# A change to a kernel

A Trainium2 kernel in raw Bass. Each change is traced through the code before it is run; then its result is given, and at the end why.

## The inputs

From the reference program:

~~~python
D_MODEL = 1024
BATCH = 1
SEQ = 1024
DEPTH = 1
HGRN_HEADS = 4
HGRN_DK = 128
HGRN_DV = 128
HGRN_WIDTH = HGRN_HEADS * HGRN_DK
CHUNK = 64
ATTN_HEADS = 8
ATTN_KV_HEADS = 2
ATTN_GROUP = ATTN_HEADS // ATTN_KV_HEADS
ATTN_HD = 64
ATTN_WIDTH = ATTN_HEADS * ATTN_HD
KV_WIDTH = ATTN_KV_HEADS * ATTN_HD
WINDOW = 128
BLOCK = 128
MIX_WIDTH = HGRN_HEADS * HGRN_DV + ATTN_WIDTH
PROJ_WIDTH = 4 * HGRN_WIDTH + ATTN_WIDTH + 2 * KV_WIDTH
SPLITS = [HGRN_WIDTH, 2 * HGRN_WIDTH, 3 * HGRN_WIDTH, 4 * HGRN_WIDTH,
          4 * HGRN_WIDTH + ATTN_WIDTH, 4 * HGRN_WIDTH + ATTN_WIDTH + KV_WIDTH]
D_FF = -(-8 * D_MODEL // (3 * 256)) * 256
EPS = 1e-6
NEG_INF = -1e30
kernel_name = "hymba_hgrn2_swa_sink_block"
_drawn_inputs = setup_inputs
def setup_inputs(seed: int = 0) -> dict:
    key = jax.random.key(seed)
    ks = jax.random.split(key, 14)
    f32 = jnp.float32
    nrm = lambda k, shape, scale: jax.random.normal(k, shape, f32) * scale
    return {
        "x": jax.random.normal(ks[0], (BATCH, SEQ, D_MODEL), f32),
        "norm1_gain": 1.0 + nrm(ks[1], (DEPTH, D_MODEL), 0.02),
        "w_in": nrm(ks[2], (DEPTH, D_MODEL, PROJ_WIDTH), D_MODEL ** -0.5),
        "hgrn_lb_logits": nrm(ks[3], (DEPTH + 1, HGRN_WIDTH), 0.5),
        "hgrn_out_gain": 1.0 + nrm(ks[4], (DEPTH, HGRN_DV), 0.02),
        "q_norm_gain": 1.0 + nrm(ks[5], (DEPTH, ATTN_HD), 0.02),
        "k_norm_gain": 1.0 + nrm(ks[6], (DEPTH, ATTN_HD), 0.02),
        "attn_sinks": nrm(ks[7], (DEPTH, ATTN_HEADS), 0.5),
        "w_out": nrm(ks[8], (DEPTH, MIX_WIDTH, D_MODEL), MIX_WIDTH ** -0.5),
        "norm2_gain": 1.0 + nrm(ks[9], (DEPTH, D_MODEL), 0.02),
        "w_ffn_gate": nrm(ks[10], (DEPTH, D_MODEL, D_FF), D_MODEL ** -0.5),
        "w_ffn_up": nrm(ks[11], (DEPTH, D_MODEL, D_FF), D_MODEL ** -0.5),
        "w_ffn_down": nrm(ks[12], (DEPTH, D_FF, D_MODEL), D_FF ** -0.5),
    }
def setup_inputs(seed=0):
    import zlib
    import numpy as np
    out = dict(_drawn_inputs(seed))
    spreads = {}
    factors = {'norm1_gain': 4.031,
     'hgrn_out_gain': 6.507,
     'q_norm_gain': 8.0,
     'k_norm_gain': 8.0,
     'attn_sinks': 64.0,
     'norm2_gain': 12.306}
    for name, (base, spread) in spreads.items():
        noise = np.random.default_rng([zlib.crc32(name.encode()), seed]).standard_normal(out[name].shape)
        drawn = base * np.exp(spread * noise) if base else spread * noise
        out[name] = __import__('jax').numpy.asarray(drawn.astype(out[name].dtype))
    for name, factor in factors.items():
        out[name] = (out[name] * factor).astype(out[name].dtype)
    return out
~~~

## The kernel

This version passes the check below. Parts that the changes do not touch are left out, as marked.

~~~python
from contextlib import ExitStack
import concourse.bass as bass
from concourse import mybir
ALU = mybir.AluOpType
ACT = mybir.ActivationFunctionType
AX = mybir.AxisListType
F32 = mybir.dt.float32
F32R = mybir.dt.float32r
BF16 = mybir.dt.bfloat16
I8 = mybir.dt.int8
P = 128
D = 1024
T = 1024
KT = D // P
HALF = 512
NH = 4
NC = T // P
HD = 64
AH, KVH = 8, 2
GRP = AH // KVH
VW = (NH * P + KVH * HD) // 2
F = 2816
FT = F // P
EPS = 1e-6
TINY = 1e-18
NEG = -1e30
LEVELS = 7
KB = 1024
N_PROJ = 5 + 3 * NH
N_UNITS = N_PROJ + 9
V_FIRST = 6
LAG = 3
def schedule():
    def proj(tiles):
        return [("P", 2 * u + half, part) for u in tiles for half in range(2) for part in range(4)]
    def tile(hd, j):
        return 5 + 3 * hd + j
    def out(group):
        parts = (2, 2, 1)[group]
        return [("O", 16 * group + g, part) for g in range(16) for part in range(parts)]
    def weights_after(d):
        if d[0] == "P" and d[1] % 2 == 1 and d[2] == 3:
            return d[1] // 2 + 2
        if d[0] == "O" and d[1] < 32 and d[1] % 4 == 3 and d[2] == 1:
            return N_PROJ + d[1] // 4 + 2
        return N_UNITS
    def mix(dense, steps, lead=0):
        res, k, n = [], 0, len(dense) - lead
        for seen, d in enumerate(dense, 1):
            res.append(d)
            if weights_after(d) < N_UNITS:
                res.append(("W", weights_after(d)))
            while k < len(steps) and seen >= lead and k * n <= (seen - lead) * len(steps):
                res += steps[k]
                k += 1
        for s in steps[k:]:
            res += s
        return res
    order = [("W", 0), ("W", 1)]
    order += [("V", n, t) for n in range(2) for t in range(NC) if (n, t) >= (0, V_FIRST)]
    for u in range(5):
        order += mix(proj([u]), [[("AM", u - 1)], [("AN", u - 1)]] if u else [], lead=3)
        order += [("AS", u)]
    f0 = proj([tile(0, 0)])
    order += mix(f0[:4], [[("AM", 4)], [("AN", 4)]], lead=2)
    units = 2 * NC
    steps = []
    for i in range(units + LAG + 1):
        steps.append([s for s in (("PV", i - LAG - 1), ("TR", i - LAG), ("SC", i), ("SN", i - 1))
                      if 0 <= s[1] < units])
    order += mix(f0[4:] + proj([tile(0, 1), tile(0, 2)]), steps, lead=1)
    order += [("H1", 0)]
    order += mix(proj([tile(1, 0)]), [[("H2", 0)], [("KT", 0), ("KE", 0), ("LV", 0, 0)], [("LV", 0, 1)]], lead=2)
    for h in range(NH):
        last = h == NH - 1
        steps = []
        for lv in range(LEVELS + 1):
            steps.append([("LM", h, lv)] + ([("LV", h, lv + 2)] if lv + 2 < LEVELS else []))
        if h:
            steps[1] += [("OM", h - 1)]
            steps[2] += [("ON", h - 1)]
            if last:
                steps[3] += [("FD", 1), ("FD", 0), ("MS", 6)]
        if not last:
            order += mix(proj([tile(h + 1, 1), tile(h + 1, 2)]), steps)
            if h == NH - 2:
                order += [("MS", i) for i in range(4)]
            order += [("H1", h + 1)]
        else:
            order += mix(out_a[8:], steps)
            order += [("FD", 2), ("FD", 3), ("F", 0)]
        steps = [[("OC", h, c)] for c in range(NC)]
        if not last:
            steps[1] += [("H2", h + 1)]
            steps[2] += [("LV", h + 1, 0)]
            steps[4] += [("KT", h + 1)]
            steps += [[("OS", h), ("KE", h + 1), ("LV", h + 1, 1)]]
        else:
            steps += [[("OS", h)], [("OM", h)], [("ON", h)], [("MS", 7)]]
            steps[2] += [("F", 1)]
            steps[5] += [("F", 2)]
        if h < NH - 2:
            order += mix(proj([tile(h + 2, 0)]), steps)
        elif h == NH - 2:
            order += [("MS", 4), ("MS", 5)] + steps[0] + steps[1]
            out_a = out(0)
            order += mix(out_a[:8], steps[2:])
        else:
            order += mix(out(1), steps)
    order += [("FD", 4), ("FD", 5)] + [("O", 32 + g, 0) for g in range(2)]
    for m in range(KT):
        order += [("O", 34 + 2 * m + half, 0) for half in range(2) if m < KT - 1]
# ... lines 113 to 115 left out
def build(nc, xT, wv, wproj, wo_a, wo_b, wo_c, wg, wu, wd, gain1, gain2, lbl, ogain, qgain, kgain, sinks, yT):
    ctx = ExitStack()
    with ctx:
        used = {}
        def at(name, kb, shape, dt=F32):
            return nc.alloc_sbuf_tensor_at(name, shape, dt, offset=16640 + int(kb * KB))
        def sem(name):
            return ctx.enter_context(nc.semaphore(name))
        ones = at("ones", 0, [P, P])
        ident = at("ident", 0.5, [P, P])
# ... lines 126 to 129 left out
        S = at("S", 5.5, [P, 2, P])
# ... lines 131 to 136 left out
        eps = small[:, 51:52]
# ... lines 138 to 149 left out
        sq = at("sq", 71, [P, 4, T])
# ... lines 151 to 168 left out
        K = at("K", 147, [P, T])
        Q = at("Q", 151, [P, T])
        B = at("B", 155, [P, T])
        DD = [at("D0", 159, [P, T]), at("D1", 163, [P, T])]
        M = [at("M0", 167, [P, T]), at("M1", 171, [P, T])]
        A = at("A", 175, [P, T])
        X0 = at("X0", 179, [P, T])
        KDT = at("KDT", 183, [P, NC, P])
        rawf, rawq = at("rawf", 187, [P, T]), at("rawq", 191, [P, T])
        rawg = [at("rawg0", 195, [P, T]), at("rawg1", 199, [P, T])]
        rs = at("rs", 203, [P, T])
        def qi(hh):
            return rec[:, hh + 1, :] if hh < NH - 1 else X0[:, :]
        def on_tmp(hh):
            return (X0, X0, rawf, M[0])[hh]
        u2hi = at("u2hi", 39, [P, KT, T], F32R)
        u2lo = at("u2lo", 91, [P, KT, T], F32R)
        nsq = at("nsq", 79, [P, 2, T])
        nrs = at("nrs", 131, [P, T])
        hidhi = at("hidhi", 71, [P, 2, T], F32R)
        hidlo = at("hidlo", 79, [P, 2, T], F32R)
        gate = [at("gate01", 87, [P, 2, HALF]), at("gate23", 123, [P, 2, HALF])]
# ... lines 191 to 194 left out
        ps = ctx.enter_context(nc.psum_tensor("ps", [P, 8, HALF], F32))
# ... lines 196 to 201 left out
        s_pool0, s_setup = sem("pool_setup_step"), sem("setup_done")
        s_lb = sem("lb_step")
        s_lbact = sem("lb_exp")
        s_sq, s_ss, s_ln, s_rs = sem("n1_square"), sem("n1_sum"), sem("n1_ln"), sem("n1_rstd")
        s_uhi, s_ulo = sem("u_hi"), sem("u_lo")
        s_rt, s_rtok = sem("rstd_t"), sem("rstd_by_token")
        s_vmm, s_vev = sem("value_group"), sem("value_evac")
        s_pmm, s_pev = sem("proj_group"), sem("proj_evac")
        s_asq, s_ass, s_aln, s_ars, s_an = sem("an_sq"), sem("an_sum"), sem("an_ln"), sem("an_rstd"), sem("an_done")
        s_scm, s_masked, s_amx, s_anm, s_asn = (sem("scores"), sem("scores_masked"), sem("row_max"),
                                                sem("row_nmax"), sem("sink_arg"))
        s_exp, s_den, s_rden, s_prob = sem("att_exp"), sem("att_den"), sem("att_rden"), sem("probs")
        s_tr, s_pte0, s_pte1 = sem("probs_t"), sem("probs_t_prev_evac"), sem("probs_t_cur_evac")
        s_pv, s_attev = sem("att_out"), sem("att_out_evac")
        s_sig, s_kq, s_lnf, s_scan, s_gm = sem("sigmoids"), sem("k_and_q"), sem("log_f"), sem("decay_sums"), sem("swish_g")
# ... lines 217 to 219 left out
        s_oc, s_st, s_oev = sem("chunk_products"), sem("state"), sem("o_evac")
        s_osq, s_oss, s_oln, s_ors, s_on1, s_on = (sem("o_square"), sem("o_sum"), sem("o_ln"), sem("o_rstd"),
                                                   sem("o_normed"), sem("o_done"))
        s_mhi, s_mlo = sem("mix_hi"), sem("mix_lo")
        s_omm, s_oadd = sem("out_group"), sem("out_added")
        s_nsq, s_nss, s_nln, s_nrs = sem("n2_square"), sem("n2_sum"), sem("n2_ln"), sem("n2_rstd")
        s_u2hi, s_u2lo = sem("u2_hi"), sem("u2_lo")
        s_fraw = [sem(f"fraw{p}_in") for p in range(6)]
        s_fhi, s_flo = sem("ffn_w_hi"), sem("ffn_w_lo")
# ... lines 229 to 233 left out
        order = schedule()
        N_CONST = 6
        VP = KT * VW // 2
        def nk(i):
            return P if i < 2 else 2 * P
        def tr_count(i):
            return i + 1 if i < 2 else 2 * i
        def unit_used(u):
            return (s_pmm, 2 * (u + 1)) if u < N_PROJ else (s_omm, 4 * (u - N_PROJ + 1))
        def out_bank(g):
            return (2 * N_PROJ + g) % 3 if g < 32 else g % 2
        def ffn_bank(first, p, half):
            return ((3, 4), (5, 6), (0, 1), (2, 7))[p][half] if first else 2 * p + half
# ... lines 247 to 297 left out
        def _(pool):
            n0 = [0]
            def step0(ins):
                n0[0] += 1
                ins.then_inc(s_pool0, 1)
                pool.wait_ge(s_pool0, n0[0])
            step0(nc.gpsimd.memset(ones[:, :], 1.0))
            step0(nc.gpsimd.memset(eps, EPS))
            step0(nc.gpsimd.memset(ident[:, :], 0.0))
            step0(nc.gpsimd.affine_select(out=ident[:, :], in_=ident[:, :], compare_op=ALU.not_equal, fill=1.0,
                                          base=0, pattern=[[-1, P]], channel_multiplier=1))
            step0(nc.gpsimd.memset(blk[:, :], 0.0))
            step0(nc.gpsimd.memset(blk[0:HD, 0:HD], 1.0))
            step0(nc.gpsimd.memset(blk[HD:P, HD:P], 1.0))
            step0(nc.gpsimd.memset(wmask[:, :], 0.0))
# ... lines 313 to 317 left out
            for lv in range(LEVELS):
                L = 1 << lv
# ... lines 320 to 331 left out
            for step in order:
                if step[0] == "H1":
                    hh = step[1]
                    if hh == 0:
                        pool.wait_ge(s_attev, NC)
                        nc.gpsimd.memset(A[:, :], 0.0).then_inc(s_setup, 1)
                    pool.wait_ge(s_sig, 3 * hh + 3)
                    gv = rawg[hh % 2]
                    nc.gpsimd.tensor_tensor(gv[:, :], gv[:, :], DD[0][:, :], ALU.mult).then_inc(s_gm, 1)
# ... lines 341 to 347 left out
                elif step[0] == "LV":
                    _, hh, lv = step
                    L = 1 << lv
# ... lines 351 to 357 left out
                    mid = b4[:, :, L - 1:L].broadcast_to([P, T // (2 * L), 2 * L])
                    nc.gpsimd.tensor_tensor(DD[lv % 2][:, :].rearrange("p (b l) -> p b l", l=2 * L), b4, mid,
                                            ALU.subtract).then_inc(s_lvs, 1)
            pool.wait_ge(s_nrs, 1)
            with pool.Fori(0, FT // 2) as i:
                for j in range(2):
                    for half in range(2):
# ... lines 365 to 369 left out
        def _(act):
            nc.scalar.preload_act_table_set("natural_log_exp_and_others")
            act.wait_ge(s_g1, 16)
            for k in range(KT):
# ... lines 374 to 377 left out
                    nc.scalar.activation(vhi[0][:, k * VP:(k + 1) * VP], vraw[:, k * VP:(k + 1) * VP], ACT.Copy)\
                        .then_inc(s_vhi, 1)
                if k >= 4:
                    act.wait_ge(s_ss, 2 * (k - 3))
                nc.scalar.activation(sq[:, k % 4, :], x[:, k, :], ACT.Square).then_inc(s_sq, 1)
            act.wait_ge(s_pool0, 2)
            act.wait_ge(s_ss, 2 * KT)
            nc.scalar.activation(rs[:, :], ps[:, 6:8, :], ACT.Ln, scale=1.0 / D, bias=eps).then_inc(s_ln, 1)
            act.wait_ge(s_ln, 1)
            nc.scalar.activation(rs[:, :], rs[:, :], ACT.Exp, scale=-0.5).then_inc(s_rs, 1)
            for i in range(2):
                act.wait_ge(s_vraw[i], 32)
# ... lines 390 to 395 left out
            def value_out(g):
                n, t = g // NC, g % NC
                act.wait_ge(s_vmm, g + 1)
                nc.scalar.activation(v[:, t, n * VW:(n + 1) * VW], ps[:, g % 8, 0:VW], ACT.Copy,
                                     scale=rtok[:, t:t + 1]).then_inc(s_vev, 1)
            for g in range(V_FIRST):
                value_out(g)
            for step in order:
                kind = step[0]
# ... lines 405 to 456 left out
                elif kind == "H1":
                    hh = step[1]
                    act.wait_ge(s_pev, 2 * (5 + 3 * hh + 3))
                    if hh == 0:
                        act.wait_ge(s_attev, NC)
                    else:
                        act.wait_ge(s_lvm, 14 * hh)
                    nc.scalar.activation(rawf[:, :], rawf[:, :], ACT.Sigmoid).then_inc(s_sig, 1)
# ... lines 465 to 489 left out
                elif kind == "LV":
                    _, hh, lv = step
                    L = 1 << lv
# ... lines 493 to 516 left out
                elif kind == "MS":
                    i = step[1]
                    if i < 4:
                        act.wait_ge(s_pmm, 2 * N_PROJ)
                        dst, src = mhi0[:, i, :], att[:, i, :]
                    else:
                        act.wait_ge(s_on, i - 3)
# ... lines 524 to 527 left out
                elif kind == "N2":
                    m = step[1]
                    act.wait_ge(s_oadd, 32 + 2 * m + 2)
                    nc.scalar.activation(u2hi[:, m, :], h[:, m, :], ACT.Copy, scale=g2[:, m:m + 1])\
                        .then_inc(s_u2hi, 1)
                    if m >= 2:
                        act.wait_ge(s_nss, 2 * (m - 1))
                    nc.scalar.activation(nsq[:, m % 2, :], h[:, m, :], ACT.Square).then_inc(s_nsq, 1)
                    if m == KT - 1:
                        act.wait_ge(s_nss, 2 * KT)
                        for half in range(2):
                            nc.scalar.activation(nrs[:, half * HALF:(half + 1) * HALF], ps[:, (2, 7)[half], :], ACT.Ln,
                                                 scale=1.0 / D, bias=eps).then_inc(s_nln, 1)
                        act.wait_ge(s_nln, 2)
                        nc.scalar.activation(nrs[:, :], nrs[:, :], ACT.Exp, scale=-0.5).then_inc(s_nrs, 1)
                elif kind == "F":
                    p = step[1]
                    act.wait_ge(s_fraw[p], 16)
                    act.wait_ge(*((s_on, 3), (s_lmm, 64), (s_lmm, 64), (s_oc, 32), (s_on, 4), (s_omm, 48))[p])
                    nc.scalar.activation(fhi[p][:, :], fraw[p][:, :], ACT.Copy).then_inc(s_fhi, 1)
            def ffn(i, last):
                for j in range(2):
                    for half in range(2):
                        act.wait_ge(s_gsc, 4 * i + (2 * j + half + 1))
                        nc.scalar.activation(gate[j][:, half, :], gate[j][:, half, :], ACT.Silu).then_inc(s_silu, 1)
                    for half in range(2):
                        act.wait_ge(s_hid, 4 * i + (2 * j + half + 1))
                        nc.scalar.activation(hidhi[:, j, half * HALF:(half + 1) * HALF], hid[:, half, :], ACT.Copy)\
                            .then_inc(s_hhi, 1)
                    for p in () if last else (2 * j, 2 * j + 1):
                        act.wait_ge(s_fraw[p], 16 * i + 32)
                        act.wait_ge(s_fmm, 8 * i + (2 * p + 2))
                        nc.scalar.activation(fhi[p][:, :], fraw[p][:, :], ACT.Copy).then_inc(s_fhi, 1)
                for p in () if last else (4, 5):
                    act.wait_ge(s_fraw[p], 16 * i + 32)
                    act.wait_ge(s_dmm, 16 * i + 16)
                    nc.scalar.activation(fhi[p][:, :], fraw[p][:, :], ACT.Copy).then_inc(s_fhi, 1)
# ... lines 565 to 568 left out
        def _(pe):
            def three(out, whi_, wlo_, xhi_, xlo_, first, last):
                nc.tensor.matmul(out, whi_, xhi_, start=first, stop=False)
                nc.tensor.matmul(out, whi_, xlo_, start=False, stop=False)
                return nc.tensor.matmul(out, wlo_, xhi_, start=False, stop=last)
            def value_part(g, k):
                n, t = g // NC, g % NC
                tok, w = slice(t * P, (t + 1) * P), slice(k * VW, (k + 1) * VW)
                return three(ps[:, g % 8, 0:VW], uhi[:, k, tok], ulo[:, k, tok], vhi[n][:, w], vlo[n][:, w],
                             k == 0, k == KT - 1)
            pe.wait_ge(s_pool0, 2)
            for k in range(KT):
# ... lines 581 to 583 left out
                for g in range(V_FIRST):
                    mm = value_part(g, k)
                    if k == KT - 1:
                        mm.then_inc(s_vmm, 1)
                for q in (2 * k, 2 * k + 1) if k < 4 else ():
                    pe.wait_ge(s_sq, q + 1)
                    for half in range(2):
                        nc.tensor.matmul(ps[:, 6 + half, :], ones[:, :], sq[:, q % 4, half * HALF:(half + 1) * HALF],
                                         start=(q == 0), stop=(q == KT - 1)).then_inc(s_ss, 1)
                if k == 6:
                    pe.wait_ge(s_rs, 1)
                    pe.wait_ge(s_setup, 1)
                    for t in range(NC):
                        mm = nc.tensor.transpose(ps[:, 6 + t // 4, (t % 4) * P:(t % 4 + 1) * P],
                                                 rs[:, t * P:(t + 1) * P], ident[:, :])
                    mm.then_inc(s_rt, 1)
            for step in order:
                kind = step[0]
                if kind == "V":
                    _, n, t = step
                    g = n * NC + t
                    if g == V_FIRST:
                        pe.wait_ge(s_rtok, 1)
                    if g >= NC:
                        pe.wait_ge(s_vev, g - 7)
# ... lines 609 to 613 left out
                elif kind == "P":
                    _, g, part = step
                    u, half = g // 2, g % 2
                    if part == 0:
                        pe.wait_ge(*((s_vev, NC + g + 1) if g < 3 else (s_pev, g - 2)))
                        pe.wait_ge(s_wlo, u + 1)
                    for k in (2 * part, 2 * part + 1):
                        w = slice(k * P, (k + 1) * P)
                        t = slice(half * HALF, (half + 1) * HALF)
                        mm = three(ps[:, g % 3, :], whi[u % 2][:, w], wlo[u % 2][:, w], uhi[:, k, t],
                                   ulo[:, k, t], k == 0, k == KT - 1)
                    if part == 3:
                        mm.then_inc(s_pmm, 1)
                elif kind == "O":
                    _, g, part = step
# ... lines 629 to 650 left out
                elif kind == "AM":
                    i = step[1]
                    pe.wait_ge(s_asq, i + 1)
                    if i == 0:
                        pe.wait_ge(s_vev, 2 * NC)
                    else:
                        pe.wait_ge(s_aln, i)
                    for half in range(2):
# ... lines 659 to 743 left out
                elif kind == "OM":
                    hh = step[1]
                    pe.wait_ge(s_osq, hh + 1)
                    for half in range(2):
                        nc.tensor.matmul(ps[:, 5 + half, :], ones[:, :],
                                         on_tmp(hh)[:, half * HALF:(half + 1) * HALF],
                                         start=True, stop=True).then_inc(s_oss, 1)
                elif kind == "N2":
                    m = step[1]
                    pe.wait_ge(s_nsq, m + 1)
                    if m == 0:
                        pe.wait_ge(s_oadd, 32)
                        pe.wait_ge(s_st, NH * NC)
                    for half in range(2):
                        nc.tensor.matmul(ps[:, (2, 7)[half], :], ones[:, :], nsq[:, m % 2, half * HALF:(half + 1) * HALF],
                                         start=(m == 0), stop=(m == KT - 1)).then_inc(s_nss, 1)
                    pe.wait_ge(s_u2lo, m + 1)
                    for p in range(2):
                        if m == 0:
# ... lines 763 to 769 left out
            def ffn(i, first):
                for p in range(2 if first else 0, 4):
                    pe.wait_ge(s_flo, 6 * i + (p + 1))
                    for half in range(2):
                        t = slice(half * HALF, (half + 1) * HALF)
                        if first:
                            pe.wait_ge(*((s_oadd, 48) if p == 2 else (s_nln, half + 1)))
                        elif p < 2:
                            pe.wait_ge(s_dadd, 16 * i + (2 * p + half - 3))
                        else:
                            pe.wait_ge((s_gsc, s_hid)[p - 2], 4 * i + (half - 1))
                        for k in range(KT):
                            w = slice(k * P, (k + 1) * P)
                            mm = three(ps[:, ffn_bank(first, p, half), :], fhi[p][:, w], flo[p][:, w], u2hi[:, k, t],
                                       u2lo[:, k, t], k == 0, k == KT - 1)
                        mm.then_inc(s_fmm, 1)
                for q in range(4):
                    for j in range(2):
                        if q == 0:
                            pe.wait_ge(s_flo, 6 * i + (4 + j + 1))
                            pe.wait_ge(s_hlo, 4 * i + (2 * j + 2))
                        for b in range(4):
                            m, half = 2 * q + b // 2, b % 2
                            if j == 0 and q:
                                pe.wait_ge(s_dadd, 16 * i + (4 * (q - 1) + b + 1))
                            w = slice(m * P, (m + 1) * P)
                            t = slice(half * HALF, (half + 1) * HALF)
                            mm = three(ps[:, (3 if first else 0) + b, :], fhi[4 + j][:, w], flo[4 + j][:, w],
                                       hidhi[:, j, t], hidlo[:, j, t], j == 0, j == 1)
                            if j:
                                mm.then_inc(s_dmm, 1)
# ... lines 801 to 804 left out
        def _(dve):
            def ffn_weights_lo(p, n):
                dve.wait_ge(s_fhi, n)
                nc.vector.tensor_tensor(flo[p][:, :], fraw[p][:, :], fhi[p][:, :].bitcast(F32), ALU.subtract)\
                    .then_inc(s_flo, 1)
            def value_weights_lo(n, i):
                c = slice(i * VP, (i + 1) * VP)
                dve.wait_ge(s_vhi, 2 * n + i + 1)
                nc.vector.tensor_tensor(vlo[n][:, c], vraw[:, c], vhi[n][:, c].bitcast(F32), ALU.subtract)\
                    .then_inc(s_vlo, 1)
# ... lines 815 to 829 left out
            for step in order:
# ... lines 831 to 848 left out
                elif kind == "P" and step[2] == 3:
# ... lines 850 to 859 left out
                        dst = (rawf, rawq, rawg[hh % 2])[j][:, cols]
                        if j == 0 and hh:
                            dve.wait_ge(s_lnf, hh)
                    nc.vector.tensor_tensor(dst, ps[:, g % 3, :], rs[:, cols], ALU.mult).then_inc(s_pev, 1)
                elif kind == "O" and step[2] == (1, 1, 0)[step[1] // 16]:
                    g = step[1]
                    m, half = g % 16 // 2, g % 2
# ... lines 867 to 878 left out
                elif kind == "SC":
                    i = step[1]
                    r, g, n_keys = i % 3, i % 2, nk(i)
                    dve.wait_ge(s_scm, i + 1)
                    if i >= 3:
                        dve.wait_ge(s_tr, tr_count(i - 3))
                    sv = sc[:, r, :, 0:n_keys]
                    pv = ps[:, 3:5, :].rearrange("p b (j n) -> p (b j) n", j=2)[:, :, 0:n_keys]
# ... lines 887 to 912 left out
                    if i:
                        dve.wait_ge(s_pv, i)
                    nc.vector.tensor_copy(pT[:, 1, :], ps[:, 6, :]).then_inc(s_pte1, 1)
                elif kind == "H1":
                    hh = step[1]
                    dve.wait_ge(s_sig, 3 * hh + 1)
                    if hh:
                        dve.wait_ge(s_lmm, 16 * hh)
                    nc.vector.tensor_scalar(K[:, :], rawf[:, :], nomlb[:, hh:hh + 1], omlb[:, hh:hh + 1],
                                            ALU.mult, ALU.add).then_inc(s_kq, 1)
                    dve.wait_ge(s_sig, 3 * hh + 2)
                    nc.vector.scalar_tensor_tensor(Q[:, :], rawq[:, :], P ** -0.5, DD[1][:, :], ALU.mult, ALU.mult)\
                        .then_inc(s_kq, 1)
                    dve.wait_ge(s_lnf, hh + 1)
                    nc.vector.tensor_tensor_scan(B[:, :], scan_keep[:, :], B[:, :], 0.0, ALU.mult, ALU.add)\
                        .then_inc(s_scan, 1)
                elif kind == "H2":
# ... lines 930 to 938 left out
                elif kind == "LV":
                    _, hh, lv = step
                    L = 1 << lv
# ... lines 942 to 998 left out
            def ffn(i, first, last):
                for j in range(2):
                    for half in range(2):
                        dve.wait_ge(s_fmm, 8 * i + (4 * j + half + 1))
                        if first and not j and not half:
                            dve.wait_ge(s_nrs, 1)
                        nc.vector.tensor_tensor(gate[j][:, half, :], ps[:, ffn_bank(first, 2 * j, half), :],
                                                nrs[:, half * HALF:(half + 1) * HALF], ALU.mult).then_inc(s_gsc, 1)
                    for half in range(2):
                        r = 2 * j + half
                        dve.wait_ge(s_fmm, 8 * i + (4 * j + 2 + half + 1))
                        dve.wait_ge(s_gr, 4 * i + (r + 1))
                        nc.vector.tensor_tensor(hid[:, half, :], ps[:, ffn_bank(first, 2 * j + 1, half), :],
                                                gate[j][:, half, :], ALU.mult).then_inc(s_hid, 1)
                    for half in range(2):
                        r = 2 * j + half
                        dve.wait_ge(s_hhi, 4 * i + (r + 1))
                        t = slice(half * HALF, (half + 1) * HALF)
                        nc.vector.tensor_tensor(hidlo[:, j, t], hid[:, half, :], hidhi[:, j, t].bitcast(F32),
                                                ALU.subtract).then_inc(s_hlo, 1)
                    for p in () if last else (2 * j, 2 * j + 1):
                        ffn_weights_lo(p, 6 * i + (6 + p + 1))
                for g in range(16):
                    m, half = g // 2, g % 2
                    dve.wait_ge(s_dmm, 16 * i + (g + 1))
                    if not first:
                        dve.wait_ge(s_dadd, 16 * i + (-16 + g + 1))
                    hv = h[:, m, half * HALF:(half + 1) * HALF]
                    nc.vector.tensor_tensor(hv, ps[:, (3 if first else 0) + g % 4, :], hv, ALU.add)\
                        .then_inc(s_dadd, 1)
                for p in () if last else (4, 5):
                    ffn_weights_lo(p, 6 * i + (6 + p + 1))
# ... lines 1031 to 1034 left out
def kernel(x, norm1_gain, w_in, hgrn_lb_logits, hgrn_out_gain, q_norm_gain, k_norm_gain, attn_sinks, w_out,
# ... lines 1036 to 1039 left out
    def tiles(w):
        k, n = w.shape
        return w.reshape(k // P, P, n // P, P).transpose(2, 1, 0, 3).reshape(n // P, P, k)
# ... lines 1043 to 1058 left out
    def pairs(rows):
        k = rows.shape[0]
        return tiles(rows).reshape(4, 2, P, k).transpose(0, 2, 1, 3).reshape(4, P, 2 * k)
# ... lines 1062 to 1082 left out
    args = [nc.dram_tensor(n, a.shape, mybir.dt.from_np(a.dtype), kind="ExternalInput").ap()
            for n, a in arrays.items()]
    y = nc.dram_tensor("yT", (D, T), F32, kind="ExternalOutput").ap()
# ... lines 1086 to 1089 left out
~~~

## The check

Each version is built for the chip and then run in the instruction-level simulator with its race detector on. The run must end, and the outputs must be finite and agree with the reference within bounds. A version can fail by a data race, a semaphore race, a deadlock, NaN or inf, wrong values, a read of memory that it has not written, or a refusal by the build. The simulator fills memory that was never written with NaN and refuses most reads of bytes that still belong to an earlier tile. The race detector takes semaphore waits and drains, with what follows from them, as order. Queue order serves between TensorE's matmuls and transposes, except in the row-tile case below; on another engine it does not order a compute instruction's write after an earlier compute instruction's read, whatever the distance. It also counts as data races, when nothing orders them, two engines on one PSUM bank and 32-partition quadrant, reads included; two matmuls from different row tiles of one tiling mode into one bank and quadrant; and two Pool instructions in which different Q7 cores both read or both write the same 16 partitions, the cores being counted from each operand's start partition. A wait on an engine's compute instruction covers its earlier compute instructions. Most reads of SBUF or PSUM bytes last written under another tensor's name are refused, padding included.

## Change 1, to the kernel above

~~~diff
--- before.py
+++ after.py
@@ -28,8 +28,10 @@
 KB = 1024
 N_PROJ = 5 + 3 * NH
 N_UNITS = N_PROJ + 9
-V_FIRST = 6
+V_FIRST = 5
 LAG = 3
+OC_EXTRA = 4
+OUT_EARLY = 12
 def schedule():
     def proj(tiles):
         return [("P", 2 * u + half, part) for u in tiles for half in range(2) for part in range(4)]
@@ -56,21 +58,29 @@
         for s in steps[k:]:
             res += s
         return res
+    dense = [d for hh in range(NH) for j in range(3) for d in proj([tile(hh, j)])]
+    dense[-8:] = [("P", 2 * N_PROJ - 2 + half, part) for part in range(4) for half in range(2)]
+    n_p = len(dense)
+    dense += out(0) + out(1)
+    taken = [0]
+    def take(n):
+        taken[0] += n
+        return dense[taken[0] - n:taken[0]]
     order = [("W", 0), ("W", 1)]
-    order += [("V", n, t) for n in range(2) for t in range(NC) if (n, t) >= (0, V_FIRST)]
+    order += [("V", n, t) for n in range(2) for t in range(NC) if (n, t) > (0, V_FIRST)]
     for u in range(5):
         order += mix(proj([u]), [[("AM", u - 1)], [("AN", u - 1)]] if u else [], lead=3)
         order += [("AS", u)]
-    f0 = proj([tile(0, 0)])
-    order += mix(f0[:4], [[("AM", 4)], [("AN", 4)]], lead=2)
+    order += mix(take(4), [[("AM", 4)], [("AN", 4)]], lead=2)
     units = 2 * NC
     steps = []
     for i in range(units + LAG + 1):
         steps.append([s for s in (("PV", i - LAG - 1), ("TR", i - LAG), ("SC", i), ("SN", i - 1))
                       if 0 <= s[1] < units])
-    order += mix(f0[4:] + proj([tile(0, 1), tile(0, 2)]), steps, lead=1)
-    order += [("H1", 0)]
-    order += mix(proj([tile(1, 0)]), [[("H2", 0)], [("KT", 0), ("KE", 0), ("LV", 0, 0)], [("LV", 0, 1)]], lead=2)
+    order += mix(take(20), steps[:units + 1], lead=1)
+    order += [("H1", 0)] + steps[units + 1] + [("HK", 0)] + steps[units + 2] + [("HQ", 0)]
+    order += mix(take(8 + OC_EXTRA), steps[units + 3:] + [[("HS", 0)], [("H2", 0)], [("LV", 0, 0)], [("KT", 0), ("KE", 0)],
+                                               [("LV", 0, 1)]], lead=2)
     for h in range(NH):
         last = h == NH - 1
         steps = []
@@ -79,34 +89,35 @@
         if h:
             steps[1] += [("OM", h - 1)]
             steps[2] += [("ON", h - 1)]
-            if last:
-                steps[3] += [("FD", 1), ("FD", 0), ("MS", 6)]
-        if not last:
-            order += mix(proj([tile(h + 1, 1), tile(h + 1, 2)]), steps)
-            if h == NH - 2:
-                order += [("MS", i) for i in range(4)]
-            order += [("H1", h + 1)]
-        else:
-            order += mix(out_a[8:], steps)
+        if last:
+            steps[3] += [("FD", 1), ("FD", 0), ("MS", 6)]
+            order += mix(take(n_p + 32 - taken[0]), steps)
             order += [("FD", 2), ("FD", 3), ("F", 0)]
-        steps = [[("OC", h, c)] for c in range(NC)]
-        if not last:
-            steps[1] += [("H2", h + 1)]
-            steps[2] += [("LV", h + 1, 0)]
-            steps[4] += [("KT", h + 1)]
-            steps += [[("OS", h), ("KE", h + 1), ("LV", h + 1, 1)]]
-        else:
-            steps += [[("OS", h)], [("OM", h)], [("ON", h)], [("MS", 7)]]
+            steps = [[("OC", h, c)] for c in range(NC)] + [[("OS", h)], [("OM", h)], [("ON", h)], [("MS", 7)]]
             steps[2] += [("F", 1)]
             steps[5] += [("F", 2)]
-        if h < NH - 2:
-            order += mix(proj([tile(h + 2, 0)]), steps)
-        elif h == NH - 2:
-            order += [("MS", 4), ("MS", 5)] + steps[0] + steps[1]
-            out_a = out(0)
-            order += mix(out_a[:8], steps[2:])
+            order += mix(take(len(dense) - taken[0]), steps)
         else:
-            order += mix(out(1), steps)
+            if h == NH - 2:
+                order += mix(take(n_p - taken[0]), steps[:6])
+                order += [("MS", 0), ("MS", 1)] + steps[6] + [("MS", 2), ("MS", 3)] + steps[7]
+            else:
+                order += mix(take(24 * (h + 2) - taken[0]), steps)
+            order += [("H1", h + 1)]
+            steps = [[("OC", h, c)] for c in range(NC)] + [[("OS", h)]]
+            steps[0] += [("HK", h + 1)]
+            steps[1] += [("HQ", h + 1)]
+            steps[3] += [("HS", h + 1)]
+            steps[4] += [("H2", h + 1)]
+            steps[5] += [("LV", h + 1, 0)]
+            steps[7] += [("KT", h + 1)]
+            steps[8] += [("KE", h + 1), ("LV", h + 1, 1)]
+            if h == NH - 2:
+                steps[6] += [("MS", 4)]
+                steps[8] += [("MS", 5)]
+                order += mix(take(OUT_EARLY), steps)
+            else:
+                order += mix(take(8 + OC_EXTRA), steps, lead=1)
     order += [("FD", 4), ("FD", 5)] + [("O", 32 + g, 0) for g in range(2)]
     for m in range(KT):
         order += [("O", 34 + 2 * m + half, 0) for half in range(2) if m < KT - 1]
@@ -184,6 +195,7 @@
         u2hi = at("u2hi", 39, [P, KT, T], F32R)
         u2lo = at("u2lo", 91, [P, KT, T], F32R)
         nsq = at("nsq", 79, [P, 2, T])
+        nacc = at("nacc", 87, [P, T])
         nrs = at("nrs", 131, [P, T])
         hidhi = at("hidhi", 71, [P, 2, T], F32R)
         hidlo = at("hidlo", 79, [P, 2, T], F32R)
@@ -202,11 +214,12 @@
         s_pool0, s_setup = sem("pool_setup_step"), sem("setup_done")
         s_lb = sem("lb_step")
         s_lbact = sem("lb_exp")
-        s_sq, s_ss, s_ln, s_rs = sem("n1_square"), sem("n1_sum"), sem("n1_ln"), sem("n1_rstd")
+        s_sq, s_acc, s_ss, s_ln, s_rs = (sem("n1_square"), sem("n1_added"), sem("n1_sum"), sem("n1_ln"),
+                                         sem("n1_rstd"))
         s_uhi, s_ulo = sem("u_hi"), sem("u_lo")
         s_rt, s_rtok = sem("rstd_t"), sem("rstd_by_token")
         s_vmm, s_vev = sem("value_group"), sem("value_evac")
-        s_pmm, s_pev = sem("proj_group"), sem("proj_evac")
+        s_pmm, s_pev, s_ufree = sem("proj_group"), sem("proj_evac"), sem("u_tiles_free")
         s_asq, s_ass, s_aln, s_ars, s_an = sem("an_sq"), sem("an_sum"), sem("an_ln"), sem("an_rstd"), sem("an_done")
         s_scm, s_masked, s_amx, s_anm, s_asn = (sem("scores"), sem("scores_masked"), sem("row_max"),
                                                 sem("row_nmax"), sem("sink_arg"))
@@ -222,7 +235,8 @@
                                                    sem("o_normed"), sem("o_done"))
         s_mhi, s_mlo = sem("mix_hi"), sem("mix_lo")
         s_omm, s_oadd = sem("out_group"), sem("out_added")
-        s_nsq, s_nss, s_nln, s_nrs = sem("n2_square"), sem("n2_sum"), sem("n2_ln"), sem("n2_rstd")
+        s_nsq, s_nacc, s_nss, s_nln, s_nrs = (sem("n2_square"), sem("n2_added"), sem("n2_sum"), sem("n2_ln"),
+                                              sem("n2_rstd"))
         s_u2hi, s_u2lo = sem("u2_hi"), sem("u2_lo")
         s_fraw = [sem(f"fraw{p}_in") for p in range(6)]
         s_fhi, s_flo = sem("ffn_w_hi"), sem("ffn_w_lo")
@@ -306,6 +320,11 @@
             step0(nc.gpsimd.memset(ident[:, :], 0.0))
             step0(nc.gpsimd.affine_select(out=ident[:, :], in_=ident[:, :], compare_op=ALU.not_equal, fill=1.0,
                                           base=0, pattern=[[-1, P]], channel_multiplier=1))
+            for k in range(1, KT):
+                pool.wait_ge(s_sq, k + 1)
+                if k > 1:
+                    pool.wait_ge(s_acc, k - 1)
+                nc.gpsimd.tensor_tensor(sq[:, 0, :], sq[:, 0, :], sq[:, 1 + k % 3, :], ALU.add).then_inc(s_acc, 1)
             step0(nc.gpsimd.memset(blk[:, :], 0.0))
             step0(nc.gpsimd.memset(blk[0:HD, 0:HD], 1.0))
             step0(nc.gpsimd.memset(blk[HD:P, HD:P], 1.0))
@@ -333,7 +352,7 @@
                 if step[0] == "H1":
                     hh = step[1]
                     if hh == 0:
-                        pool.wait_ge(s_attev, NC)
+                        pool.wait_ge(s_tr, tr_count(2 * NC - 1))
                         nc.gpsimd.memset(A[:, :], 0.0).then_inc(s_setup, 1)
                     pool.wait_ge(s_sig, 3 * hh + 3)
                     gv = rawg[hh % 2]
@@ -358,6 +377,11 @@
                     mid = b4[:, :, L - 1:L].broadcast_to([P, T // (2 * L), 2 * L])
                     nc.gpsimd.tensor_tensor(DD[lv % 2][:, :].rearrange("p (b l) -> p b l", l=2 * L), b4, mid,
                                             ALU.subtract).then_inc(s_lvs, 1)
+            for m in range(1, KT):
+                pool.wait_ge(s_nsq, m + 1)
+                if m > 1:
+                    pool.wait_ge(s_nacc, m - 1)
+                nc.gpsimd.tensor_tensor(nacc[:, :], nacc[:, :], nsq[:, m % 2, :], ALU.add).then_inc(s_nacc, 1)
             pool.wait_ge(s_nrs, 1)
             with pool.Fori(0, FT // 2) as i:
                 for j in range(2):
@@ -378,10 +402,10 @@
                     nc.scalar.activation(vhi[0][:, k * VP:(k + 1) * VP], vraw[:, k * VP:(k + 1) * VP], ACT.Copy)\
                         .then_inc(s_vhi, 1)
                 if k >= 4:
-                    act.wait_ge(s_ss, 2 * (k - 3))
-                nc.scalar.activation(sq[:, k % 4, :], x[:, k, :], ACT.Square).then_inc(s_sq, 1)
+                    act.wait_ge(s_acc, k - 3)
+                nc.scalar.activation(sq[:, 1 + k % 3 if k else 0, :], x[:, k, :], ACT.Square).then_inc(s_sq, 1)
             act.wait_ge(s_pool0, 2)
-            act.wait_ge(s_ss, 2 * KT)
+            act.wait_ge(s_ss, 2)
             nc.scalar.activation(rs[:, :], ps[:, 6:8, :], ACT.Ln, scale=1.0 / D, bias=eps).then_inc(s_ln, 1)
             act.wait_ge(s_ln, 1)
             nc.scalar.activation(rs[:, :], rs[:, :], ACT.Exp, scale=-0.5).then_inc(s_rs, 1)
@@ -398,7 +422,7 @@
                 act.wait_ge(s_vmm, g + 1)
                 nc.scalar.activation(v[:, t, n * VW:(n + 1) * VW], ps[:, g % 8, 0:VW], ACT.Copy,
                                      scale=rtok[:, t:t + 1]).then_inc(s_vev, 1)
-            for g in range(V_FIRST):
+            for g in range(V_FIRST + 1):
                 value_out(g)
             for step in order:
                 kind = step[0]
@@ -458,7 +482,7 @@
                     hh = step[1]
                     act.wait_ge(s_pev, 2 * (5 + 3 * hh + 3))
                     if hh == 0:
-                        act.wait_ge(s_attev, NC)
+                        act.wait_ge(s_scm, 2 * NC)
                     else:
                         act.wait_ge(s_lvm, 14 * hh)
                     nc.scalar.activation(rawf[:, :], rawf[:, :], ACT.Sigmoid).then_inc(s_sig, 1)
@@ -517,7 +541,7 @@
                 elif kind == "MS":
                     i = step[1]
                     if i < 4:
-                        act.wait_ge(s_pmm, 2 * N_PROJ)
+                        act.wait_ge(*((s_ufree, i + 1) if i < 3 else (s_pmm, 2 * N_PROJ)))
                         dst, src = mhi0[:, i, :], att[:, i, :]
                     else:
                         act.wait_ge(s_on, i - 3)
@@ -530,21 +554,20 @@
                     act.wait_ge(s_oadd, 32 + 2 * m + 2)
                     nc.scalar.activation(u2hi[:, m, :], h[:, m, :], ACT.Copy, scale=g2[:, m:m + 1])\
                         .then_inc(s_u2hi, 1)
-                    if m >= 2:
-                        act.wait_ge(s_nss, 2 * (m - 1))
-                    nc.scalar.activation(nsq[:, m % 2, :], h[:, m, :], ACT.Square).then_inc(s_nsq, 1)
-                    if m == KT - 1:
-                        act.wait_ge(s_nss, 2 * KT)
-                        for half in range(2):
-                            nc.scalar.activation(nrs[:, half * HALF:(half + 1) * HALF], ps[:, (2, 7)[half], :], ACT.Ln,
-                                                 scale=1.0 / D, bias=eps).then_inc(s_nln, 1)
-                        act.wait_ge(s_nln, 2)
-                        nc.scalar.activation(nrs[:, :], nrs[:, :], ACT.Exp, scale=-0.5).then_inc(s_nrs, 1)
+                    if m >= 3:
+                        act.wait_ge(s_nacc, m - 2)
+                    dst = nsq[:, m % 2, :] if m else nacc[:, :]
+                    nc.scalar.activation(dst, h[:, m, :], ACT.Square).then_inc(s_nsq, 1)
                 elif kind == "F":
                     p = step[1]
                     act.wait_ge(s_fraw[p], 16)
                     act.wait_ge(*((s_on, 3), (s_lmm, 64), (s_lmm, 64), (s_oc, 32), (s_on, 4), (s_omm, 48))[p])
                     nc.scalar.activation(fhi[p][:, :], fraw[p][:, :], ACT.Copy).then_inc(s_fhi, 1)
+            act.wait_ge(s_nss, 2)
+            nc.scalar.activation(nrs[:, 0:HALF], ps[:, 2, :], ACT.Ln, scale=1.0 / D, bias=eps).then_inc(s_nln, 1)
+            nc.scalar.activation(nrs[:, HALF:T], ps[:, 7, :], ACT.Ln, scale=1.0 / D, bias=eps).then_inc(s_nln, 1)
+            act.wait_ge(s_nln, 2)
+            nc.scalar.activation(nrs[:, :], nrs[:, :], ACT.Exp, scale=-0.5).then_inc(s_nrs, 1)
             def ffn(i, last):
                 for j in range(2):
                     for half in range(2):
@@ -585,24 +608,25 @@
                     mm = value_part(g, k)
                     if k == KT - 1:
                         mm.then_inc(s_vmm, 1)
-                for q in (2 * k, 2 * k + 1) if k < 4 else ():
-                    pe.wait_ge(s_sq, q + 1)
-                    for half in range(2):
-                        nc.tensor.matmul(ps[:, 6 + half, :], ones[:, :], sq[:, q % 4, half * HALF:(half + 1) * HALF],
-                                         start=(q == 0), stop=(q == KT - 1)).then_inc(s_ss, 1)
-                if k == 6:
-                    pe.wait_ge(s_rs, 1)
-                    pe.wait_ge(s_setup, 1)
-                    for t in range(NC):
-                        mm = nc.tensor.transpose(ps[:, 6 + t // 4, (t % 4) * P:(t % 4 + 1) * P],
-                                                 rs[:, t * P:(t + 1) * P], ident[:, :])
-                    mm.then_inc(s_rt, 1)
+            pe.wait_ge(s_acc, KT - 1)
+            for half in range(2):
+                nc.tensor.matmul(ps[:, 6 + half, :], ones[:, :], sq[:, 0, half * HALF:(half + 1) * HALF],
+                                 start=True, stop=True).then_inc(s_ss, 1)
+            for k in range(KT):
+                mm = value_part(V_FIRST, k)
+            mm.then_inc(s_vmm, 1)
+            pe.wait_ge(s_rs, 1)
+            pe.wait_ge(s_pool0, 4)
+            for t in range(NC):
+                mm = nc.tensor.transpose(ps[:, 6 + t // 4, (t % 4) * P:(t % 4 + 1) * P],
+                                         rs[:, t * P:(t + 1) * P], ident[:, :])
+            mm.then_inc(s_rt, 1)
             for step in order:
                 kind = step[0]
                 if kind == "V":
                     _, n, t = step
                     g = n * NC + t
-                    if g == V_FIRST:
+                    if g == V_FIRST + 1:
                         pe.wait_ge(s_rtok, 1)
                     if g >= NC:
                         pe.wait_ge(s_vev, g - 7)
@@ -617,11 +641,13 @@
                     if part == 0:
                         pe.wait_ge(*((s_vev, NC + g + 1) if g < 3 else (s_pev, g - 2)))
                         pe.wait_ge(s_wlo, u + 1)
-                    for k in (2 * part, 2 * part + 1):
+                    for k in (part, part + 4) if u == N_PROJ - 1 else (2 * part, 2 * part + 1):
                         w = slice(k * P, (k + 1) * P)
                         t = slice(half * HALF, (half + 1) * HALF)
                         mm = three(ps[:, g % 3, :], whi[u % 2][:, w], wlo[u % 2][:, w], uhi[:, k, t],
                                    ulo[:, k, t], k == 0, k == KT - 1)
+                    if u == N_PROJ - 1 and half and part < 3:
+                        mm.then_inc(s_ufree, 1)
                     if part == 3:
                         mm.then_inc(s_pmm, 1)
                 elif kind == "O":
@@ -652,6 +678,7 @@
                     i = step[1]
                     pe.wait_ge(s_asq, i + 1)
                     if i == 0:
+                        pe.wait_ge(s_setup, 1)
                         pe.wait_ge(s_vev, 2 * NC)
                     else:
                         pe.wait_ge(s_aln, i)
@@ -750,13 +777,6 @@
                                          start=True, stop=True).then_inc(s_oss, 1)
                 elif kind == "N2":
                     m = step[1]
-                    pe.wait_ge(s_nsq, m + 1)
-                    if m == 0:
-                        pe.wait_ge(s_oadd, 32)
-                        pe.wait_ge(s_st, NH * NC)
-                    for half in range(2):
-                        nc.tensor.matmul(ps[:, (2, 7)[half], :], ones[:, :], nsq[:, m % 2, half * HALF:(half + 1) * HALF],
-                                         start=(m == 0), stop=(m == KT - 1)).then_inc(s_nss, 1)
                     pe.wait_ge(s_u2lo, m + 1)
                     for p in range(2):
                         if m == 0:
@@ -783,6 +803,11 @@
                             mm = three(ps[:, ffn_bank(first, p, half), :], fhi[p][:, w], flo[p][:, w], u2hi[:, k, t],
                                        u2lo[:, k, t], k == 0, k == KT - 1)
                         mm.then_inc(s_fmm, 1)
+                        if first and p == 2 and half == 0:
+                            pe.wait_ge(s_nacc, KT - 1)
+                            for x2 in range(2):
+                                nc.tensor.matmul(ps[:, (2, 7)[x2], :], ones[:, :], nacc[:, x2 * HALF:(x2 + 1) * HALF],
+                                                 start=True, stop=True).then_inc(s_nss, 1)
                 for q in range(4):
                     for j in range(2):
                         if q == 0:
@@ -860,6 +885,8 @@
                         dst = (rawf, rawq, rawg[hh % 2])[j][:, cols]
                         if j == 0 and hh:
                             dve.wait_ge(s_lnf, hh)
+                        if j < 2 and hh:
+                            dve.wait_ge(s_kq, 2 * hh - 1 + j)
                     nc.vector.tensor_tensor(dst, ps[:, g % 3, :], rs[:, cols], ALU.mult).then_inc(s_pev, 1)
                 elif kind == "O" and step[2] == (1, 1, 0)[step[1] // 16]:
                     g = step[1]
@@ -880,6 +907,8 @@
                     i = step[1]
                     r, g, n_keys = i % 3, i % 2, nk(i)
                     dve.wait_ge(s_scm, i + 1)
+                    if i == 0:
+                        dve.wait_ge(s_setup, 1)
                     if i >= 3:
                         dve.wait_ge(s_tr, tr_count(i - 3))
                     sv = sc[:, r, :, 0:n_keys]
@@ -913,16 +942,20 @@
                     if i:
                         dve.wait_ge(s_pv, i)
                     nc.vector.tensor_copy(pT[:, 1, :], ps[:, 6, :]).then_inc(s_pte1, 1)
-                elif kind == "H1":
+                elif kind == "HK":
                     hh = step[1]
                     dve.wait_ge(s_sig, 3 * hh + 1)
                     if hh:
                         dve.wait_ge(s_lmm, 16 * hh)
                     nc.vector.tensor_scalar(K[:, :], rawf[:, :], nomlb[:, hh:hh + 1], omlb[:, hh:hh + 1],
                                             ALU.mult, ALU.add).then_inc(s_kq, 1)
+                elif kind == "HQ":
+                    hh = step[1]
                     dve.wait_ge(s_sig, 3 * hh + 2)
                     nc.vector.scalar_tensor_tensor(Q[:, :], rawq[:, :], P ** -0.5, DD[1][:, :], ALU.mult, ALU.mult)\
                         .then_inc(s_kq, 1)
+                elif kind == "HS":
+                    hh = step[1]
                     dve.wait_ge(s_lnf, hh + 1)
                     nc.vector.tensor_tensor_scan(B[:, :], scan_keep[:, :], B[:, :], 0.0, ALU.mult, ALU.add)\
                         .then_inc(s_scan, 1)
~~~

### Trace

1. The diff in order.
- Constants: `V_FIRST` 5, `OC_EXTRA` 4, `OUT_EARLY` 12.
- `schedule`: one `dense` list consumed by `take`; the last projection unit goes part by part over both halves; H1 is split into H1/HK/HQ/HS; H2, LV, KT, KE and MS move.
- `nacc` at 87 KB; semaphores `s_acc`, `s_ufree`, `s_nacc`.
- Pool: adds on `sq` during setup, the A memset wait, adds on `nacc`.
- ACT: `sq` slots, `s_ss` wait, H1 wait, MS wait, N2 squares, Ln/Exp after the loop.
- PE: one sum over `sq[:, 0]`, group 5 alone, transposes, `s_setup` moved, `s_ufree`, N2 sums moved into `ffn`.
- DVE: `s_kq` before raw evacuations, `s_setup` at SC 0, H1 split.

2. Does `take` cover everything in order? There are 12 tiles of 8 entries, so `n_p` = 96, plus 32 + 32 = 160. Takes: 4, 20 (24), 12 (36). h=0: 48-36 = 12 (48), then 12 (60). h=1: 72-60 = 12 (72), then 12 (84). h=2: 96-84 = 12 (96), then 12 (108). h=3: 128-108 = 20 (128), then 32 (160). The total is exact. V groups `> (0, 5)` start at 6, and groups 0..5 are issued and evacuated earlier (`range(V_FIRST + 1)`).

3. Is a `sq` slot overwritten while read? k=1,2,3,4,5,6,7 use slots 2,3,1,2,3,1,2. k=4 rewrites slot 2, which add 1 reads, and waits `s_acc` 1; k=5 waits 2 for slot 3; k=7 waits 4, the add that read slot 2. Add k waits `s_sq` k+1 and the previous add. The add is fp32 SBUF to SBUF, legal on Pool, and each Q7 core keeps its own partitions. PE waits `s_acc` 7. No cycle shows: adds need squares and `s_pool0` steps 1..4, and squares need only earlier adds.

4. Banks 6 and 7 at the start: the sums open both with `start=True`; ACT waits `s_ss` 2, met by two increments; the transposes wait `s_rs`, after the Ln has read both banks. Group 5 lies in bank 5. `ident` is ready at `s_pool0` 4 (ones, eps, ident memset, affine_select), so the earlier setup wait is not needed there.

5. Which readers of setup data lost their order? PE now waits `s_setup` before AM 0, the first blk matmul; DVE waits before SC 0, which leads to wmask and, later on the same engine, `scan_keep`. AN follows the AM sums. The second increment of `s_setup` comes later from the same Pool queue and cannot satisfy the first wait early. Other setup buffers are in lines left out (313-317, 320-331).

6. Head 0: `steps[:17]` end with SC 15 and SN 15, so ACT H1's `s_scm` 16 is met by work PE already has ahead. HK comes after TR 14, HQ after TR 15, HS after PV 15. A's memset waits `s_tr` 30. Which attention tensors share DD, B, K or A is in left-out lines, so that overlap is not decided by the print.

7. Can the new `s_kq` wait block DVE on itself? Head 1: rawf waits 1, rawq 2; HK 0 and HQ 0 precede that mix. Head 2, in h=0's mix of 12 with `lead=1`, n=11, nine steps: step 0 (HK 1) at seen=1; step 1 (HQ 1) when 11 <= (seen-1)*9, seen=3. rawf evacuates at seen=4 and 8 needing 3, rawq at seen=12 needing 4. Both are already issued ahead. Head 3 repeats with 5 and 6; rawq's second half follows in the next mix. `s_lnf` hh comes from ACT's H1, issued before.

8. H1 for head 1 waits `s_pev` 22; units 0..10 give 22 evacuations and sit before it. HK 1 needs `s_lmm` 16, all LM matmuls already ahead on PE. HQ follows `s_sig` 5, so DD[1] is written. HS at step 3 precedes H2 at step 4 and LV at step 5, so later consumers keep their order. For rawg0, ON 0 is in step 2, inserted by seen=3 of h=1's mix, while tile(2,2) first evacuates at seen=8.

9. The last unit: groups 32 and 33 occupy banks 2 and 0, open together in different banks, so neither start clears the other's bits (the Trainium skill's PSUM page puts that clear at a bank and its quadrants). k runs 0,4,1,5,2,6,3,7: start at k=0, stop at k=7. Part 0 waits `s_pev` 30 and 31. `s_ufree` rises after group 33's part, when group 32's same part is already issued; the Trainium skill's TensorE page says matmuls complete in program order. It frees tiles p and p+4; MS 0..2 wait 1..3 and MS 3 waits `s_pmm` 34. The address of `mhi0` is left out; the freed pairs fit a 4+4 split. `att` was evacuated long before; PE's `s_pev` waits carry DVE order, though the engine of that evacuation is unseen.

10. Could early output groups starve? Twelve O entries precede or interleave with MS 4 and 5. `out(0)` has 2 parts per group and its matmuls are left out; if it uses the four `att` tiles, MS 0..3 before H1 3 supply them. MS 6 and 7 stay where the b and c groups used them. Weight units 17, 18, 19 follow `weights_after` unchanged.

11. N2 accumulation: m=0 writes `nacc`, m=1 slot 1, m=2 slot 0, m=3 slot 1 after `s_nacc` 1, m=7 slot 1 after 5. Add m waits `s_nsq` m+1, so add 1 also covers `nacc`. PE waits 7. `nacc` is 4 KiB, 87..91, ending where `u2lo` begins; it overlaps `gate01`, whose first write waits `s_nrs`, behind `s_nss` and PE's read. The earlier tenant of 87..91 is not printed; ACT writes there after `s_oadd` 34.

12. The removed PE block held `s_oadd` 32 and `s_st` 32 for banks 2 and 7. The new sums follow p=2 half 0, which waited `s_oadd` 48, covering bank 2. Bank 7 is covered if the state reads are on DVE, since a wait on its later adds covers its earlier instructions; those lines are left out. p=3 waits `s_nln` 1 and 2 before reopening banks 2 and 7. ACT's Ln follows `s_nss` 2, issued by PE before p=3, so no cycle forms. Banks 3..6 for p=0,1 rely on PE's kept wait for `s_u2lo`; the DVE lines that raise it are left out.

13. Weighing: no fault follows from printed lines. The riskiest new access is the sum into banks 2 and 7 inside the first `ffn`, closed by `(s_oadd, 48) if p == 2` before it and by `(s_nln, half+1)` after it. The remaining risk is overlap with unprinted tensors at H1 0, at 87 KB and in `mhi0`, where a failure would be a data race. The forecast is a pass.

Verdict before the run: it passes the check (chance of passing: 77 in 100).

### Result

The version passed the check.

## Why change 1 passed

A near version failed with a data race:

~~~text
RaceCondition: Single-core race (core 0)
WRITE(rawf_98) without proper synchronization with prior op READ(rawf_98) which is DVE instruction #275, but this WRITE is only synchronized with DVE instructions through #274.
[cut]
~~~

From that version to this one:

~~~diff
--- before.py
+++ after.py
@@ -886,4 +886,6 @@
                         if j == 0 and hh:
                             dve.wait_ge(s_lnf, hh)
+                        if j < 2 and hh:
+                            dve.wait_ge(s_kq, 2 * hh - 1 + j)
                     nc.vector.tensor_tensor(dst, ps[:, g % 3, :], rs[:, cols], ALU.mult).then_inc(s_pev, 1)
                 elif kind == "O" and step[2] == (1, 1, 0)[step[1] // 16]:
~~~

The fragile place is DVE's reuse of `rawf`. HK reads it in `nc.vector.tensor_scalar(K[:, :], rawf[:, :], ...)`, and a later `P` evacuation overwrites it with the next head's gate.

Both are DVE instructions. By the check's stated rule, queue order on that engine does not order a write after an earlier read. The message shows this: the write is synchronized with DVE "through #274", one short of the reader, #275.

The two versions differ only in `dve.wait_ge(s_kq, 2 * hh - 1 + j)`. For j = 0 it waits for the previous head's HK, for j = 1 for its HQ. `s_kq` rises on those very instructions, so each count is exact: 1 and 2 for head 1, 3 and 4 for head 2, 5 and 6 for head 3.

The kernel before the change had the same read and write without this wait. There H2 stood before the first evacuation: at entry 2 for head 0 and entry 1 for head 1, against entry 4. Likely H2's wait on `s_scan` covered the K read; its body is left out.

Now the scan is split off. With h = 0, HK 1 lands at entry 1, the `rawf` evacuation at 4, HS at 5 and H2 at 6, so that cover comes too late. The message does not name the head; likely the reader is HK 1.

On a chip. No chip run of this version is shown, and a pass in the simulator leaves that open.

The trace in hindsight. The forecast was right. Step 7 comes nearest: it shows that the new `s_kq` waits are always met by HK and HQ issued ahead. It asks only whether they block, never which read they protect; the pass therefore was not reasoned from the real risk.

The recounted values agree: `take` ends at 160, HQ 1 at entry 3, evacuations at 4, 8 and 12.

Steps 5, 6, 9, 10, 11 and 12 rested partly on left-out lines: setup data, attention overlaps, `mhi0`, the `out(0)` matmuls, the earlier tenant at 87 KB, and the state reads of bank 7. The pass settles those doubts for the simulator only.

To carry over. When a block of same-engine instructions is split and spread over a schedule, list each buffer it reads and find the completion wait that orders the next write to it; on DVE, queue order does not serve in this check. A wait that used to come from a later piece of the block may now come after the overwrite.
